# A change to a kernel

A Trainium2 kernel in raw Bass. Each change is traced through the code before it is run; then its result is given, and at the end why.

## The inputs

From the reference program:

~~~python
D_MODEL = 1024
BATCH = 1
SEQ = 512
DEPTH = 2
N_HEADS = 16
HEAD_DIM = D_MODEL // N_HEADS
D_FF = -(-8 * D_MODEL // (3 * 256)) * 256
N_A_LAYERS = DEPTH // 2
N_B_LAYERS = DEPTH - N_A_LAYERS
BLOCK = 128
ROPE_THETA = 10000.0
NORM_EPS = 1e-6
DILATED_BRANCHES = ((128, 1), (512, 4), (2048, 16))
DEPTH_2 = 1
CHUNK = 64
D_SHORT = D_MODEL
D_CONF = D_MODEL
SHORT_K = 3
CONF_K = 31
D_FF_2 = -(-8 * D_MODEL // (3 * 256)) * 256
N_MOD = 6
EPS = 1e-6
LN_EPS = 1e-5
SPLITS = (D_SHORT, 2 * D_SHORT, 3 * D_SHORT,
          3 * D_SHORT + D_CONF, 3 * D_SHORT + 2 * D_CONF,
          3 * D_SHORT + 2 * D_CONF + D_MODEL)
D_IN = 3 * D_SHORT + 2 * D_CONF + 2 * D_MODEL
_drawn_inputs = setup_inputs
def setup_inputs(seed=0):
    out = dict(first_inputs(seed))
    for name, value in second_inputs(seed + 1).items():
        if name != "x":
            out[name + "_2"] = value
    return out
def setup_inputs(seed=0):
    import zlib
    import numpy as np
    out = dict(_drawn_inputs(seed))
    spreads = {}
    factors = {'norm_mix': 3.285,
     'norm_kv': 8.0,
     'norm_ffn': 2.92,
     'norm_final': 2.728,
     'norm_mix_g_2': 3.016,
     'conv_conf_b_2': 27.103,
     'conf_ln_g_2': 51.937,
     'conf_ln_b_2': 183.037,
     'norm_ffn_g_2': 3.701}
    for name, (base, spread) in spreads.items():
        noise = np.random.default_rng([zlib.crc32(name.encode()), seed]).standard_normal(out[name].shape)
        drawn = base * np.exp(spread * noise) if base else spread * noise
        out[name] = __import__('jax').numpy.asarray(drawn.astype(out[name].dtype))
    for name, factor in factors.items():
        out[name] = (out[name] * factor).astype(out[name].dtype)
    return out
~~~

## The kernel

This version passes the check below. Parts that the changes do not touch are left out, as marked.

~~~python
from contextlib import ExitStack
import numpy as np
import concourse.bass as bass
from concourse import mybir
F32 = mybir.dt.float32
F32R = mybir.dt.float32r
BF16 = mybir.dt.bfloat16
ALU = mybir.AluOpType
ACT = mybir.ActivationFunctionType
P = 128
SEQ = 512
D = 1024
KD = D // P
HEADS = 16
HD = 64
PAIRS = HEADS // 2
DFF = 2816
FT = DFF // P
PARTS = (8, 8, 6)
SHORT_K = 3
CONF_K = 31
EPS = 1e-6
LN_EPS = 1e-5
BLK = 128
NB = SEQ // BLK
NEG = -1e30
U_QKV = (0, 50)
U_WO = (12, 62)
U_FFN = (16, 66, 140)
U_CONF, U_SHORT, U_GA, U_GB, U_CO, U_OUT = 100, 108, 120, 128, 132, 136
ADA_TILES = PARTS[0] + KD + PARTS[1]
assert ADA_TILES * 2 == 48
U_END = U_FFN[2] + (2 * FT + len(PARTS) * KD) // 2
CHUNKS = ((0, 384), (384, 768), (768, 1280))
OFF_K = {3: 0, 2: 128, 1: 384, 0: 768}
OFF_Q = {0: 0, 1: 128, 2: 384, 3: 768}
TRI = 1280
C_ID, C_ONE, C_NTRI, C_NONE, C_MASK, C_PERM, C_COS, C_SIN, C_COUNT = 0, 128, 256, 384, 512, 640, 768, 1280, 1792
C_ALL = C_COUNT + TRI
V_MIX0, V_MIX1, V_KV, V_FFN0, V_FFN1, V_FIN, V_MIX2, V_CB, V_LG, V_LB, V_FFN2, V_FIN2, V_C, V_ADA = (
    0, 8, 16, 24, 32, 40, 48, 56, 64, 72, 80, 88, 96, 104)
V_SW = V_ADA + 48
V_CW = V_SW + KD * SHORT_K
V_ALL = V_CW + KD * CONF_K
M_SH1, M_SC1, M_G1, M_SH2, M_SC2, M_G2 = 0, 8, 16, 24, 32, 40
ND = 21
NV_OPS = ND + 1
NP_OPS = 2 * (CONF_K - ND) - 1
def constants():
# ... lines 50 to 65 left out
    t[:, C_COS:C_COS + SEQ] = np.tile(np.cos(angle), (4, 1))
    t[:, C_SIN:C_SIN + SEQ] = np.tile(np.sin(angle), (4, 1))
# ... lines 68 to 76 left out
def wait(eng, sem, value):
    if isinstance(value, int) and value <= 0:
        return
    eng.wait_ge(sem, value)
def wait_apart(eng, sem, value, passed):
    eng.wait_ge(sem, value)
    if not isinstance(value, int):
        eng.sem_inc(passed, 1)
def loop(eng, lo, hi, body, peel=False):
    if peel:
        body(lo)
        lo += 1
    with eng.Fori(lo, hi) as i:
        body(i)
def build_program(nc, x_t, const_d, vec_d, stream, ada_w, out_t):
    with ExitStack() as ctx:
        def sb(name, shape, dt=F32, stack=ctx):
            return stack.enter_context(nc.sbuf_tensor(name, shape, dt))
        def sem(name):
            return ctx.enter_context(nc.semaphore(name))
# ... lines 97 to 99 left out
        raw = [sb(f"raw{s}", [P, KD, P]) for s in range(2)]
        wh = [sb(f"wh{s}", [P, KD, P], F32R) for s in range(2)]
        wl = [sb(f"wl{s}", [P, KD, P], F32R) for s in range(2)]
# ... lines 103 to 135 left out
        PADC = CONF_K - 1
        PADS = SHORT_K - 1
# ... lines 138 to 141 left out
        G = [ctx.enter_context(nc.psum_tensor(f"G{s}", [P, SEQ], F32)) for s in range(2)]
        Z = [ctx.enter_context(nc.psum_tensor(f"Z{s}", [P, SEQ], F32)) for s in range(3)]
        O = ctx.enter_context(nc.psum_tensor("O", [P, SEQ], F32))
        T = ctx.enter_context(nc.psum_tensor("T", [P, SEQ], F32))
        M = ctx.enter_context(nc.psum_tensor("M", [P, SEQ], F32))
# ... lines 147 to 149 left out
        w_hi, w_lo = sem("w_hi"), sem("w_lo")
# ... lines 151 to 163 left out
        x_hi, x_lo = sem("x_hi"), sem("x_lo")
# ... lines 165 to 177 left out
        silu, a_raw, a_hi, a_lo = sem("silu"), sem("a_raw"), sem("a_hi"), sem("a_lo")
# ... lines 179 to 186 left out
        centred, ln_t, ln_s, u_hi, u_lo = [sem(n) for n in ("centred", "ln_t", "ln_s", "u_hi", "u_lo")]
        mix_t, mix_hi, mix_lo = sem("mix_t"), sem("mix_hi"), sem("mix_lo")
        done, stored = sem("done"), sem("stored")
        passed = sem("passed")
        block = ctx.enter_context(nc.Block())
        def f32(ap):
            return ap.bitcast(F32)
        def tile(buf, n):
            return buf[:, n, :] if isinstance(n, int) else buf[:, bass.ds(n, 1), :].rearrange("p a s -> p (a s)")
        def col(buf, n):
            return buf[:, n:n + 1] if isinstance(n, int) else buf[:, bass.ds(n, 1)]
# ... lines 198 to 201 left out
        S_IN, S_FFN0, S_MID, S_FFN1, S_FIN, S_MIX2, S_MEAN, S_VAR, S_FFN2, S_OUT = range(10)
        @block.sync
        def _(eng):
            def load(u, s):
                wait(eng, w_lo, 2 * (u - 1) + s + 1)
                g = 2 * u + s
                src = stream[g] if isinstance(g, int) else stream[bass.ds(g, 1)].rearrange("a p k c -> (a p) k c")
                eng.dma_start(raw[s][:, :, :], src).then_inc(landed[s], 16)
            eng.dma_start(vec[:, :], vec_d).then_inc(in_vec, 16)
            load(0, 0)
            for n in range(KD):
                eng.dma_start(h[:, n, :], x_t[:, n, :]).then_inc(in_h[n], 16)
                if n == 1:
                    load(0, 1)
            eng.dma_start(con[:, :], const_d).then_inc(in_con, 16)
            def load_ada(j, s):
                wait(eng, ada_sum, j - 1)
                src = ada_w[j] if isinstance(j, int) else ada_w[bass.ds(j, 1)].rearrange("a p k c -> (a p) k c")
                eng.dma_start(araw[s][:, :, :], src).then_inc(ada_land[s], 16)
            at = 1
            for which in range(2):
                u, j = U_FFN[which], ADA_TILES * which
                with eng.Fori(at, u) as v:
                    load(v, 0)
                    load(v, 1)
                def beside_up(w):
                    for s in range(2):
                        load(2 * w + u + s, 0)
                        load(2 * w + u + s, 1)
                        load_ada(2 * w + j + s, s)
                loop(eng, 0, PARTS[0] // 2, beside_up, peel=which == 0)
                u, j = u + PARTS[0], j + PARTS[0]
                with eng.Fori(0, KD // 2) as w:
                    for s in range(2):
                        load(w + u, s)
                        load_ada(2 * w + j + s, s)
                u, j = u + KD // 2, j + KD
                with eng.Fori(0, PARTS[1] // 2) as w:
                    beside_up(w)
                at = u + PARTS[1]
            with eng.Fori(at, U_END) as v:
                load(v, 0)
                load(v, 1)
            for n in range(KD):
                eng.wait_ge(done, n + 1)
                eng.dma_start(out_t[:, n, :], h[:, n, :]).then_inc(stored, 16)
            eng.wait_ge(stored, 16 * KD)
        @block.scalar
        def _(eng):
            def split_hi(u, s):
                if isinstance(u, int) and u >= U_END:
                    return
                wait(eng, landed[s], 16 * (u + 1))
                wait(eng, used, 2 * (u - 1) + s + 1)
                eng.activation(wh[s][:, :, :], raw[s][:, :, :], ACT.Copy).then_inc(w_hi, 1)
            def square(n, s, count, src, ready, value):
                wait_apart(eng, ready, value, passed)
                if not isinstance(count, int) or count > 1:
                    wait_apart(eng, sq_added, count - 1, passed)
                eng.activation(sq[s][:, :], tile(src, n), ACT.Square).then_inc(sq_ready, 1)
            def residual(u0, rnd, gains=None, gains2=None, gains_sq=None, last=False):
                def pair(u):
                    for s in range(2):
                        n = 2 * (u - u0) + s
                        split_hi(u + 1, s)
                        wait_apart(eng, evac[s], u + 1, passed)
                        if gains is not None:
                            eng.activation(tile(xh, n), tile(h, n), ACT.Copy,
                                           scale=col(vec, gains + n)).then_inc(x_hi, 1)
                        if gains2 is not None:
                            eng.activation(tile(x2h, n), tile(h, n), ACT.Copy,
                                           scale=col(vec, gains2 + n)).then_inc(x2_hi, 1)
                        square(n, s, 8 * rnd + n, h, evac[s], u + 1)
                        if gains_sq is not None:
                            wait_apart(eng, sq2_added, n + 1, passed)
                            eng.activation(tmp[s][:, :], tile(h, n), ACT.Square,
                                           scale=col(vec, gains_sq + n)).then_inc(sq2_ready, 1)
                with eng.Fori(u0, u0 + KD // 2 - last) as u:
                    pair(u)
                if last:
                    pair(u0 + KD // 2 - 1)
            def attention(layer):
                base = PAIRS * layer
                def slot(i, par, gemm=True, attn=True):
                    p = 2 * i + par
                    a, gp = p - 1, p + base
                    def step(j):
                        g = 3 * par + j
                        return U_QKV[layer] + 3 * i + g // 2, g % 2
                    def split(j):
                        if gemm:
                            u, s = step(j)
                            split_hi(u + 1, s)
# ... lines 295 to 305 left out
                    def weights_a(hh):
                        n = 3 * (2 * a + hh)
                        for c, (lo, hi) in enumerate(CHUNKS):
                            eng.wait_ge(cum, n + c + 1)
                            eng.activation(wa[:, lo:hi], Z[c][:, 0:hi - lo], ACT.Exp).then_inc(w_exp, 1)
                    def exp_b(hh):
                        eng.wait_ge(zneg, 2 * a + hh + 1)
                        for b in range(NB):
                            o, w = OFF_Q[b], BLK * (b + 1)
                            eng.activation(ez[:, o:o + w], sp[:, o:o + w], ACT.Exp, bias=small[:, 4 + b:5 + b],
                                           accum_out=small[:, 8 + b:9 + b]).then_inc(p_exp, 1)
                    def copy_b(hh):
                        for c in (0, 2):
                            lo, hi = CHUNKS[c]
                            eng.wait_ge(p_tr, 3 * (2 * a + hh) + c + 1)
                            eng.activation(sp[:, lo:hi], Z[c][:, 0:hi - lo], ACT.Copy).then_inc(p_cp_a, 1)
                    def copy_hi(dst, j):
                        if layer == 0:
                            u, s = step(j)
                            eng.wait_ge(evac[s], u + 1)
                        else:
                            eng.wait_ge(roped, 2 * p + j + 1)
                        eng.activation(dst[par][:, :], qkv[j][:, :], ACT.Copy).then_inc(qk_hi, 1)
                    def values():
                        eng.wait_ge(v_tr, gp)
                        eng.activation(vn[1 - par][:, :, :].rearrange("p b d -> p (b d)"), T[:, :],
                                       ACT.Copy).then_inc(v_nat, 1)
                    def out_hi():
                        wait_apart(eng, pv_done, 2 * gp, passed)
                        eng.activation(tile(yh, a), O[:, :], ACT.Copy).then_inc(o_hi, 1)
# ... lines 336 to 378 left out
                slot(PAIRS // 2, 0, gemm=False)
            def ffn(which, hid, last):
                u, f = U_FFN[which], FT * which
                for part, nt in enumerate(PARTS):
                    with eng.Fori(u, u + nt) as v:
                        n = v - u
                        split_hi(v + 1, 0)
                        if which < 2:
                            eng.wait_ge(evac[0], v + 1)
                            eng.activation(si[:, :], gs[:, :], ACT.Silu).then_inc(silu, 1)
                            split_hi(v + 1, 1)
                            wait_apart(eng, a_raw, n + f + 1, passed)
                            eng.activation(tile(hid, n), af[:, :], ACT.Copy).then_inc(a_hi, 1)
                        else:
                            eng.wait_ge(used, 2 * v + 1)
                            eng.wait_ge(evac[1], v)
                            eng.activation(sgt[:, :], G[0][:, :], ACT.Silu).then_inc(evac[0], 1)
                            split_hi(v + 1, 1)
                            wait_apart(eng, evac[1], v + 1, passed)
                            eng.activation(tile(hid, n), csb[:, :], ACT.Copy).then_inc(a_hi, 1)
                    u, f = u + nt, f + nt
                    if part < len(PARTS) - 1:
                        with eng.Fori(u, u + KD // 2) as v:
                            split_hi(v + 1, 0)
                            split_hi(v + 1, 1)
                    else:
                        last(u)
                    u += KD // 2
            def modulated(shift, dst, before):
                with eng.Fori(0, KD // 2) as i:
                    for s in range(2):
                        n = 2 * i + s
                        wait_apart(eng, mod_t, n + before + 1, passed)
                        eng.activation(tile(dst, n), tmp[s][:, :], ACT.Identity,
                                       bias=col(modc, shift + n)).then_inc(x_hi, 1)
            eng.wait_ge(in_vec, 16)
            eng.activation(cs[:, :], vec[:, V_C:V_C + KD], ACT.Silu).then_inc(cs_ready, 1)
            for n in range(KD):
# ... lines 417 to 419 left out
                eng.activation(xh[:, n, :], h[:, n, :], ACT.Copy,
                               scale=vec[:, V_MIX0 + n:V_MIX0 + n + 1]).then_inc(x_hi, 1)
                square(n, n % 2, n, h, in_h[n], 16)
            eng.preload_act_table_set("natural_log_exp_and_others")
# ... lines 424 to 439 left out
                    def step(j):
                        g = 3 * par + j
                        return U_SHORT + 3 * i + g // 2, g % 2
# ... lines 443 to 459 left out
            def split_b(n):
                split_hi(U_GB + n // 2 + 1, n % 2)
            def gate_b(n):
                u, s = U_GB + n // 2, n % 2
                eng.wait_ge(used, 2 * u + s + 1)
                eng.activation(sgb[:, n, :], G[s][:, :], ACT.Sigmoid).then_inc(evac[s], 1)
            def ln_hi(n):
                eng.wait_ge(ln_t, n + 1)
                eng.activation(acc[:, n, :], acc[:, n, :], ACT.Silu, scale=vec[:, V_LG + n:V_LG + n + 1],
                               bias=vec[:, V_LB + n:V_LB + n + 1]).then_inc(ln_s, 1)
                eng.wait_ge(ln_s, n + 1)
                eng.activation(yh[:, n, :], acc[:, n, :], ACT.Copy).then_inc(u_hi, 1)
# ... lines 472 to 485 left out
            with eng.Fori(U_CO, U_CO + KD // 2) as u:
                for s in range(2):
                    n = 2 * (u - U_CO) + s
                    split_hi(u + 1, s)
                    wait_apart(eng, mix_t, n + 1, passed)
                    eng.activation(tile(xh, n), tmp[s][:, :], ACT.Copy).then_inc(mix_hi, 1)
            residual(U_OUT, Q_FFN2)
            modulated(M_SH2, yh, KD)
            ffn(2, xh, lambda u: residual(u, Q_OUT, last=True))
        @block.vector
        def _(eng):
            def split_lo(u, s):
                if isinstance(u, int) and u >= U_END:
                    return
                eng.wait_ge(w_hi, 2 * u + s + 1)
                eng.tensor_tensor(wl[s][:, :, :], raw[s][:, :, :], f32(wh[s][:, :, :]), ALU.subtract).then_inc(w_lo, 1)
            def operand_lo(hi, lo, n, gain, hi_sem, lo_sem, count):
                eng.wait_ge(hi_sem, count + 1)
                eng.scalar_tensor_tensor(tile(lo, n), tile(h, n), gain, f32(tile(hi, n)), ALU.mult,
                                         ALU.subtract).then_inc(lo_sem, 1)
            def residual(u0, gate=None, x_before=None, x2_before=None, gains=None, gains2=None, last=False):
                def pair(u):
                    for s in range(2):
                        n = 2 * (u - u0) + s
                        eng.wait_ge(used, 2 * u + s + 1)
                        if gate is None:
                            eng.tensor_tensor(tile(h, n), G[s][:, :], tile(h, n), ALU.add).then_inc(evac[s], 1)
                        else:
                            eng.scalar_tensor_tensor(tile(h, n), G[s][:, :], col(modc, gate + n), tile(h, n),
                                                     ALU.mult, ALU.add).then_inc(evac[s], 1)
                        split_lo(u + 1, s)
                        if gains is not None:
                            eng.wait_ge(evac[s], u + 1)
                            operand_lo(xh, xl, n, col(vec, gains + n), x_hi, x_lo, x_before + n)
                        if gains2 is not None:
                            operand_lo(x2h, x2l, n, col(vec, gains2 + n), x2_hi, x2_lo, x2_before + n)
                with eng.Fori(u0, u0 + KD // 2 - last) as u:
                    pair(u)
                if last:
                    pair(u0 + KD // 2 - 1)
            def statistic(idx, eps, between=None):
                r = idx - (idx > S_MEAN)
                eng.wait_ge(stat, idx + 1)
                eng.tensor_scalar(var4[:, :], O[:, 0:NB], 1.0 / D, eps, ALU.mult, ALU.add).then_inc(var_ready, 1)
                eng.wait_ge(root_ready, r + 1)
                eng.tensor_tensor(tmp[0][:, :].rearrange("p (b t) -> p b t", b=NB),
                                  ident.unsqueeze(1).to_broadcast([P, NB, P]),
                                  root4[:, :].unsqueeze(2).to_broadcast([P, NB, P]), ALU.mult).then_inc(diag_ready, 1)
                if between is not None:
                    split_lo(*between)
                eng.wait_ge(spread, r + 1)
                eng.tensor_copy(rstd[:, :], O[:, :]).then_inc(rstd_ready, 1)
# ... lines 538 to 542 left out
                    def step(j):
                        g = 3 * par + j
                        return U_QKV[layer] + 3 * i + g // 2, g % 2
# ... lines 546 to 587 left out
                    def inverse_b(hh):
                        n = 2 * a + hh
                        eng.wait_ge(p_exp, NB * n + NB)
                        eng.reciprocal(small[:, 12:16], small[:, 8:12]).then_inc(rden, 1)
                        eng.wait_ge(rden, n + 1)
                        eng.tensor_tensor(sq[hh][:, :].rearrange("p (b t) -> p b t", b=NB),
                                          ident.unsqueeze(1).to_broadcast([P, NB, P]),
                                          small[:, 12:16].unsqueeze(2).to_broadcast([P, NB, P]),
                                          ALU.mult).then_inc(den_diag, 1)
                    def copy_b(hh):
                        lo, hi = CHUNKS[1]
                        eng.wait_ge(p_tr, 3 * (2 * a + hh) + 2)
                        eng.tensor_copy(sp[:, lo:hi], Z[1][:, 0:hi - lo]).then_inc(p_cp_d, 1)
                    def rotate(j):
                        eng.wait_ge(perm, 2 * p + j + 1)
                        eng.tensor_tensor(tmp[j][:, :], T[:, :], con[:, C_SIN:C_SIN + SEQ], ALU.mult).then_inc(rot, 1)
                    def out_lo():
                        eng.wait_ge(o_hi, gp)
                        eng.tensor_tensor(tile(yl, a), O[:, :], f32(tile(yh, a)), ALU.subtract).then_inc(o_lo, 1)
# ... lines 607 to 642 left out
            def ffn(which, last):
                u, f = U_FFN[which], FT * which
                for part, nt in enumerate(PARTS):
                    def hidden(v):
                        n = v - u
                        if which < 2:
                            eng.wait_ge(used, 2 * v + 1)
                            wait(eng, silu, n + f)
                            eng.tensor_tensor(gs[:, :], G[0][:, :], rstd[:, :], ALU.mult).then_inc(evac[0], 1)
                            if not (isinstance(v, int) and v == U_FFN[which]):
                                split_lo(v + 1, 0)
                            eng.wait_ge(used, 2 * v + 2)
                            wait(eng, a_raw, n + f)
                            eng.tensor_tensor(us[:, :], G[1][:, :], rstd[:, :], ALU.mult).then_inc(evac[1], 1)
                            split_lo(v + 1, 1)
                        else:
                            split_lo(v + 1, 0)
                            eng.wait_ge(used, 2 * v + 2)
                            eng.wait_ge(evac[0], v + 1)
                            eng.wait_ge(a_lo, n + f)
                            eng.tensor_tensor(csb[:, :], G[1][:, :], sgt[:, :], ALU.mult).then_inc(evac[1], 1)
                            split_lo(v + 1, 1)
                    loop(eng, u, u + nt, hidden, peel=which < 2 and part == 0)
                    u, f = u + nt, f + nt
                    if part < len(PARTS) - 1:
                        residual(u, gate=M_G2 if which == 2 else None)
                    else:
                        last(u)
                    u += KD // 2
            def modulated(gm, shift, hi, lo, before, x_before):
                with eng.Fori(0, KD // 2) as i:
                    for s in range(2):
                        n = 2 * i + s
                        eng.wait_ge(x_lo, n + x_before - 1)
                        eng.scalar_tensor_tensor(tmp[s][:, :], tile(h, n), col(gmc, gm + n), rstd[:, :], ALU.mult,
                                                 ALU.mult).then_inc(mod_t, 1)
                    for s in range(2):
                        n = 2 * i + s
                        eng.wait_ge(x_hi, n + x_before + 1)
                        eng.wait_ge(mod_t, n + before + 1)
                        eng.scalar_tensor_tensor(tile(lo, n), tmp[s][:, :], col(modc, shift + n), f32(tile(hi, n)),
                                                 ALU.add, ALU.subtract).then_inc(x_lo, 1)
            def taps(t, part, parts):
                for k in range(-(-ND * part // parts), -(-ND * (part + 1) // parts)):
                    total = tile(acc, t) if k % 2 == 0 else rstd[:, :]
                    weight = col(vec, CONF_K * t + V_CW + k)
                    window = tile(cin[:, :, k:k + SEQ], t)
                    if k == 1:
                        wait(eng, tap_d, NV_OPS * t)
                    if k < 2:
                        eng.tensor_scalar(total, window, weight, None, ALU.mult).then_inc(tap_d, 1)
                    else:
                        eng.wait_ge(tap_d, NV_OPS * t + k - 1)
                        eng.scalar_tensor_tensor(total, window, weight, total, ALU.mult, ALU.add).then_inc(tap_d, 1)
            def conv_end(t):
                eng.wait_ge(tap_d, NV_OPS * t + ND)
                eng.tensor_tensor(tile(acc, t), tile(acc, t), rstd[:, :], ALU.add).then_inc(tap_d, 1)
                eng.wait_ge(tap_p, NP_OPS * t + NP_OPS)
                eng.wait_ge(tap_d, NV_OPS * t + NV_OPS)
                eng.scalar_tensor_tensor(tile(acc, t), tile(acc, t), col(vec, V_CB + t), tmp[0][:, :], ALU.add,
                                         ALU.add).then_inc(u_ready, 1)
# ... lines 704 to 730 left out
            def diagonal():
                eng.tensor_tensor(tmp[0][:, :].rearrange("p (b t) -> p b t", b=NB),
                                  ident.unsqueeze(1).to_broadcast([P, NB, P]),
                                  root4[:, :].unsqueeze(2).to_broadcast([P, NB, P]), ALU.mult).then_inc(diag_ready, 1)
            def output(n):
                eng.scalar_tensor_tensor(h[:, n, :], h[:, n, :], vec[:, V_FIN + n:V_FIN + n + 1], rstd[:, :],
                                         ALU.mult, ALU.mult).then_inc(y_ready, 1)
# ... lines 738 to 783 left out
                    def step(j):
                        g = 3 * par + j
                        return U_SHORT + 3 * i + g // 2, g % 2
# ... lines 787 to 845 left out
            def ln_lo(n):
                eng.wait_ge(u_hi, n + 1)
                eng.tensor_tensor(yl[:, n, :], acc[:, n, :], f32(yh[:, n, :]), ALU.subtract).then_inc(u_lo, 1)
# ... lines 849 to 864 left out
            def mix(u):
                for s in range(2):
                    n = 2 * (u - U_CO) + s
                    wait(eng, mix_lo, n - 1)
                    eng.wait_ge(used, 2 * u + s + 1)
                    eng.tensor_tensor(tmp[s][:, :], G[s][:, :], tile(sgb, n), ALU.mult).then_inc(evac[s], 1)
                    split_lo(u + 1, s)
                    eng.wait_ge(evac[s], u + 1)
                    eng.tensor_tensor(tmp[s][:, :], tmp[s][:, :], tile(ma, n), ALU.add).then_inc(mix_t, 1)
                    eng.wait_ge(mix_hi, n + 1)
                    eng.tensor_tensor(tile(xl, n), tmp[s][:, :], f32(tile(xh, n)), ALU.subtract).then_inc(mix_lo, 1)
            loop(eng, U_CO, U_CO + KD // 2, mix, peel=True)
            residual(U_OUT, gate=M_G1)
            statistic(S_FFN2, EPS)
            eng.wait_ge(rstd_ready, 8)
            modulated(KD, M_SH2, yh, yl, KD, 5 * KD)
            ffn(2, lambda u: residual(u, gate=M_G2, last=True))
            statistic(S_OUT, EPS)
            eng.wait_ge(rstd_ready, 9)
            for n in range(KD):
# ... lines 885 to 887 left out
        def _(eng):
            def clear(count):
                eng.memset(ssum[:, :], 0.0).then_inc(ss_clear, 1)
                eng.wait_ge(ss_clear, count + 1)
            def add_square(s, count):
                eng.wait_ge(sq_ready, count + 1)
                wait(eng, sq_added, count)
                eng.tensor_tensor(ssum[:, :], ssum[:, :], sq[s][:, :], ALU.add).then_inc(sq_added, 1)
            def add_round(rnd, second=False):
                with eng.Fori(0, KD // 2) as i:
                    for s in range(2):
                        add_square(s, 2 * i + s + 8 * rnd)
                        if second:
                            eng.wait_ge(sq2_ready, 2 * i + s + 1)
                            eng.wait_ge(sq2_added, 2 * i + s + 2)
                            eng.tensor_tensor(ssum2, ssum2, tmp[s][:, :], ALU.add).then_inc(sq2_added, 1)
            def inverse_root(idx, cleared):
                eng.wait_ge(var_ready, idx + 1)
                eng.tensor_tensor(root4[:, :], var4[:, :], mhalf[:, 0:1].to_broadcast([P, NB]), ALU.pow)\
                   .then_inc(root_ready, 1)
                clear(cleared)
            def attention(layer):
                base = PAIRS * layer
                def slot(i, par, gemm=True, attn=True):
                    p = 2 * i + par
                    a, gp = p - 1, p + base
                    def lo(dst_h, dst_l, j):
                        eng.wait_ge(qk_hi, 2 * gp + j + 1)
                        eng.tensor_tensor(dst_l[par][:, :], qkv[j][:, :], f32(dst_h[par][:, :]),
                                          ALU.subtract).then_inc(qk_lo, 1)
                    def rotate(j):
                        eng.wait_ge(rot, 2 * p + j + 1)
                        eng.tensor_tensor(qkv[j][:, :], qkv[j][:, :], con[:, C_COS:C_COS + SEQ],
                                          ALU.mult).then_inc(roped_c, 1)
                        eng.wait_ge(roped_c, 2 * p + j + 1)
                        eng.tensor_tensor(qkv[j][:, :], qkv[j][:, :], tmp[j][:, :], ALU.add).then_inc(roped, 1)
                    if layer == 0:
                        if gemm:
                            lo(qh, ql, 0)
                            lo(kh, kl, 1)
                    else:
                        if gemm:
                            rotate(0)
                            lo(qh, ql, 0)
                            rotate(1)
                            lo(kh, kl, 1)
# ... lines 934 to 939 left out
            def fold_ada(j, s):
                eng.wait_ge(ada_land[s], 8 * (j + 2 - s))
                wait(eng, ada_sum, j)
                eng.tensor_tensor(aprod[:, :, :], araw[s][:, :, :], cs[:, :].unsqueeze(2).to_broadcast([P, KD, P]),
                                  ALU.mult).then_inc(ada_fold, 1)
                for m, half in enumerate((4, 2)):
                    eng.wait_ge(ada_fold, 3 * j + m + 1)
                    eng.tensor_tensor(aprod[:, 0:half, :], aprod[:, 0:half, :], aprod[:, half:2 * half, :],
                                      ALU.add).then_inc(ada_fold, 1)
                eng.wait_ge(ada_fold, 3 * j + 3)
                wait(eng, ada_mm, j - 1)
                eng.tensor_tensor(asum[s][:, :], aprod[:, 0, :], aprod[:, 1, :], ALU.add).then_inc(ada_sum, 1)
            def ffn(which, hid_h, hid_l, rnd):
                f = FT * which
                def hidden(m, part):
                    n = m - f
                    if which < 2:
                        u = U_FFN[which] + sum(PARTS[:part]) + part * (KD // 2)
                        eng.wait_ge(silu, m + 1)
                        eng.wait_ge(evac[1], u + n + 1)
                        wait(eng, a_lo, m)
                        eng.tensor_tensor(af[:, :], si[:, :], us[:, :], ALU.mult).then_inc(a_raw, 1)
                        eng.wait_ge(a_hi, m + 1)
                        eng.tensor_tensor(tile(hid_l, n), af[:, :], f32(tile(hid_h, n)), ALU.subtract)\
                           .then_inc(a_lo, 1)
                    else:
                        eng.wait_ge(a_hi, m + 1)
                        eng.tensor_tensor(tile(hid_l, n), csb[:, :], f32(tile(hid_h, n)), ALU.subtract)\
                           .then_inc(a_lo, 1)
                for part, nt in enumerate(PARTS):
                    j = ADA_TILES * which + (PARTS[0] + KD) * part
                    if which < 2 and part < 2:
                        def with_ada(w):
                            for s in range(2):
                                fold_ada(2 * w + j + s, s)
                                hidden(2 * w + f + s, part)
                        loop(eng, 0, nt // 2, with_ada, peel=f == 0)
                    else:
                        loop(eng, f, f + nt, lambda m: hidden(m, part), peel=f == 0)
                    f += nt
                    if which < 2 and part == 0:
                        with eng.Fori(0, KD // 2) as w:
                            for s in range(2):
                                fold_ada(2 * w + (j + nt) + s, s)
                add_round(rnd, second=which == 1)
            def taps(t):
                for k in range(ND, CONF_K):
                    m = k - ND
                    src = tile(cin[:, :, k:k + SEQ], t)
                    weight = col(vec, CONF_K * t + V_CW + k).to_broadcast([P, SEQ])
                    if m == 0:
                        wait(eng, u_ready, t)
                        eng.tensor_tensor(tmp[0][:, :], src, weight, ALU.mult).then_inc(tap_p, 1)
                    else:
                        before = NP_OPS * t + 2 * m - 1
                        eng.wait_ge(tap_p, before)
                        eng.tensor_tensor(tmp[1][:, :], src, weight, ALU.mult).then_inc(tap_p, 1)
                        eng.wait_ge(tap_p, before + 1)
                        eng.tensor_tensor(tmp[0][:, :], tmp[0][:, :], tmp[1][:, :], ALU.add).then_inc(tap_p, 1)
            def add_u(t):
                eng.wait_ge(u_ready, t + 1)
                wait(eng, u_added, t)
                eng.tensor_tensor(ssum[:, :], ssum[:, :], tile(acc, t), ALU.add).then_inc(u_added, 1)
            eng.memset(mhalf[:, :], -0.5).then_inc(ss_clear, 1)
            clear(1)
# ... lines 1005 to 1022 left out
            def conv(t):
                eng.wait_ge(evac[1], U_CONF + t + 1)
                taps(t)
                add_u(t)
# ... lines 1027 to 1034 left out
            inverse_root(S_OUT, 11)
        @block.tensor
        def _(eng):
            def product(u, s, src_h, src_l, ready, before, kt=KD, ks=None):
                for k in (range(kt) if ks is None else ks):
                    if k == 0:
                        eng.wait_ge(w_lo, 2 * u + s + 1)
                        wait(eng, evac[s], u)
                    eng.wait_ge(ready, before + k + 1)
                    eng.matmul(G[s][:, :], wh[s][:, k, :], src_h[:, k, :], start=k == 0, stop=False)
                    eng.matmul(G[s][:, :], wh[s][:, k, :], src_l[:, k, :], start=False, stop=False)
                    mm = eng.matmul(G[s][:, :], wl[s][:, k, :], src_h[:, k, :], start=False, stop=k == kt - 1)
                    if k == kt - 1:
                        mm.then_inc(used, 1)
            def steps(u0, pairs, src_h, src_l, ready, before, kt=KD):
                with eng.Fori(u0, u0 + pairs) as u:
                    for s in range(2):
                        product(u, s, src_h, src_l, ready, before, kt)
            def both(u, src_h, src_l, ready, before):
                for k in range(KD):
                    for s in range(2):
                        product(u, s, src_h, src_l, ready, before, ks=[k])
            def statistic(ready, count, total=ssum, at=0):
                eng.wait_ge(ready, count)
                for b in range(NB):
                    mm = eng.matmul(O[:, at + b:at + b + 1], total[:, BLK * b:BLK * b + BLK], ones[:, 0:1], start=True, stop=True)
                mm.then_inc(stat, 1)
            def spread_root(idx):
                eng.wait_ge(diag_ready, idx - (idx > S_MEAN) + 1)
                eng.matmul(O[:, :], ones, tmp[0][:, :], start=True, stop=True).then_inc(spread, 1)
            def attention(layer):
                base = PAIRS * layer
                x_before = 2 * KD * layer
                def slot(i, par, gemm=True, attn=True):
                    p = 2 * i + par
                    a, gp, ap = p - 1, p + base, 1 - par
                    def step(j):
                        g = 3 * par + j
                        return U_QKV[layer] + 3 * i + g // 2, g % 2
# ... lines 1074 to 1131 left out
                    def transpose_b(hh):
                        eng.wait_ge(den_diag, 2 * a + hh + 1)
                        for c, strips in enumerate(((3, 2), (1,), (0,))):
                            for b in strips:
                                for q in range(b, NB):
                                    o = OFF_K[b] - CHUNKS[c][0] + BLK * (q - b)
                                    at = OFF_Q[q] + BLK * b
                                    mm = eng.matmul(Z[c][:, o:o + BLK], ez[:, at:at + BLK], sq[hh][:, BLK * q:BLK * q + BLK],
                                                start=True, stop=True)
                            mm.then_inc(p_tr, 1)
# ... lines 1142 to 1158 left out
                    def values():
                        u, s = step(-1)
                        eng.wait_ge(evac[s], u + 1)
                        if layer == 1:
                            eng.wait_ge(rot, 2 * p)
                        for b in range(NB):
                            mm = eng.transpose(T[:, BLK * b:BLK * b + BLK], qkv[2][:, BLK * b:BLK * b + BLK], ident)
                        mm.then_inc(v_tr, 1)
                    def swap(j):
                        u, s = step(j)
                        eng.wait_ge(evac[s], u + 1)
                        if j == 0:
                            wait(eng, v_nat, gp)
                        else:
                            eng.wait_ge(rot, 2 * p + 1)
                        eng.matmul(T[:, :], con[:, C_PERM:C_PERM + P], qkv[j][:, :], start=True, stop=True)\
                           .then_inc(perm, 1)
# ... lines 1176 to 1235 left out
            def modulation(j, s):
                eng.wait_ge(ada_sum, j + 1)
                eng.matmul(col(M, j), asum[s][:, :], ones[:, 0:1], start=True, stop=True).then_inc(ada_mm, 1)
            def ffn(which, src_h, src_l, hid_h, hid_l, x_before, stat_idx=None, count=None):
                u, f = U_FFN[which], FT * which
                for part, nt in enumerate(PARTS):
                    j = ADA_TILES * which + (PARTS[0] + KD) * part - 2
                    if part == 0 and stat_idx is not None:
                        product(u, 0, src_h, src_l, x_lo, x_before)
                        statistic(sq_added, count)
                        product(u, 1, src_h, src_l, x_lo, x_before, ks=range(0, 7))
                        spread_root(stat_idx)
                        product(u, 1, src_h, src_l, x_lo, x_before, ks=range(7, KD))
                        steps(u + 1, 1, src_h, src_l, x_lo, x_before)
                    elif part == 0:
                        both(u, src_h, src_l, x_lo, x_before)
                        steps(u + 1, nt - 1, src_h, src_l, x_lo, x_before)
                    if which < 2 and part < 2:
                        with eng.Fori(1 - part, nt // 2) as w:
                            for m in range(2):
                                product(2 * w + u + m, 0, src_h, src_l, x_lo, x_before)
                                modulation(2 * w + j + m, m)
                                product(2 * w + u + m, 1, src_h, src_l, x_lo, x_before)
                    elif part > 0:
                        steps(u, nt, src_h, src_l, x_lo, x_before)
                    u += nt
                    if which < 2 and part == 2:
                        for s in range(2):
                            modulation(ADA_TILES * (which + 1) - 2 + s, s)
                    with eng.Fori(0, KD // 2) as w:
                        for s in range(2):
                            product(w + u, s, hid_h, hid_l, a_lo, f, nt)
                            if which < 2 and part == 0:
                                modulation(2 * w + (j + nt) + s, s)
                    u, f = u + KD // 2, f + nt
            def output(layer):
                for s in range(2):
                    product(U_WO[layer], s, yh, yl, o_lo, PAIRS * layer, ks=[KD - 1])
                steps(U_WO[layer] + 1, 3, yh, yl, o_lo, PAIRS * layer)
# ... lines 1275 to 1311 left out
def tiles(w):
    k, n = w.shape
    return w.reshape(k // P, P, n // P, P).transpose(2, 1, 0, 3)
def ffn_tiles(gate, up, down):
    g, u, at = tiles(gate), tiles(up), 0
    out = []
    for nt in PARTS:
        out.append(np.stack([g[at:at + nt], u[at:at + nt]], 1).reshape(2 * nt, P, KD, P))
        d = np.zeros((KD, P, KD, P), down.dtype)
        d[:, :, 0:nt] = tiles(down[at * P:(at + nt) * P])
        out.append(d)
        at += nt
    return out
def columns(v):
    return v.reshape(-1, P).T
def kernel(**inp):
# ... lines 1328 to 1359 left out
    args = [nc.dram_tensor(k, list(v.shape), F32, kind="ExternalInput").ap() for k, v in arrays.items()]
    args.append(nc.dram_tensor("out_t", [P, KD, SEQ], F32, kind="ExternalOutput").ap())
# ... lines 1362 to 1365 left out
~~~

## The check

Each version is built for the chip and then run in the instruction-level simulator with its race detector on. The run must end, and the outputs must be finite and agree with the reference within bounds. A version can fail by a data race, a semaphore race, a deadlock, NaN or inf, wrong values, a read of memory that it has not written, or a refusal by the build. The simulator fills memory that was never written with NaN and refuses most reads of bytes that still belong to an earlier tile.

## Change 1, to the kernel above

~~~diff
--- before.py
+++ after.py
@@ -187,6 +187,8 @@
         centred, ln_t, ln_s, u_hi, u_lo = [sem(n) for n in ("centred", "ln_t", "ln_s", "u_hi", "u_lo")]
         mix_t, mix_hi, mix_lo = sem("mix_t"), sem("mix_hi"), sem("mix_lo")
         done, stored = sem("done"), sem("stored")
+        w_neg = sem("w_neg")
+        lo_land = [sem("lo_land0"), sem("lo_land1")]
         passed = sem("passed")
         block = ctx.enter_context(nc.Block())
         def f32(ap):
@@ -202,8 +204,11 @@
         S_IN, S_FFN0, S_MID, S_FFN1, S_FIN, S_MIX2, S_MEAN, S_VAR, S_FFN2, S_OUT = range(10)
         @block.sync
         def _(eng):
-            def load(u, s):
-                wait(eng, w_lo, 2 * (u - 1) + s + 1)
+            def load(u, s, summed=False):
+                if summed:
+                    eng.wait_ge(lo_land[s], 16 * (u - 1 - U_FFN[2]))
+                else:
+                    wait(eng, w_lo, 2 * (u - 1) + s + 1)
                 g = 2 * u + s
                 src = stream[g] if isinstance(g, int) else stream[bass.ds(g, 1)].rearrange("a p k c -> (a p) k c")
                 eng.dma_start(raw[s][:, :, :], src).then_inc(landed[s], 16)
@@ -239,9 +244,12 @@
                 with eng.Fori(0, PARTS[1] // 2) as w:
                     beside_up(w)
                 at = u + PARTS[1]
-            with eng.Fori(at, U_END) as v:
+            with eng.Fori(at, U_FFN[2] + 2) as v:
                 load(v, 0)
                 load(v, 1)
+            with eng.Fori(U_FFN[2] + 2, U_END) as v:
+                load(v, 0, True)
+                load(v, 1, True)
             for n in range(KD):
                 eng.wait_ge(done, n + 1)
                 eng.dma_start(out_t[:, n, :], h[:, n, :]).then_inc(stored, 16)
@@ -254,6 +262,11 @@
                 wait(eng, landed[s], 16 * (u + 1))
                 wait(eng, used, 2 * (u - 1) + s + 1)
                 eng.activation(wh[s][:, :, :], raw[s][:, :, :], ACT.Copy).then_inc(w_hi, 1)
+            def split_negative(u, s):
+                if isinstance(u, int) and u >= U_END:
+                    return
+                split_hi(u, s)
+                eng.activation(wl[s][:, :, :], raw[s][:, :, :], ACT.Copy, scale=-1.0).then_inc(w_neg, 1)
             def square(n, s, count, src, ready, value):
                 wait_apart(eng, ready, value, passed)
                 if not isinstance(count, int) or count > 1:
@@ -263,7 +276,7 @@
                 def pair(u):
                     for s in range(2):
                         n = 2 * (u - u0) + s
-                        split_hi(u + 1, s)
+                        (split_negative if last else split_hi)(u + 1, s)
                         wait_apart(eng, evac[s], u + 1, passed)
                         if gains is not None:
                             eng.activation(tile(xh, n), tile(h, n), ACT.Copy,
@@ -379,10 +392,11 @@
                 slot(PAIRS // 2, 0, gemm=False)
             def ffn(which, hid, last):
                 u, f = U_FFN[which], FT * which
+                split = split_hi if which < 2 else split_negative
                 for part, nt in enumerate(PARTS):
                     with eng.Fori(u, u + nt) as v:
                         n = v - u
-                        split_hi(v + 1, 0)
+                        split(v + 1, 0)
                         if which < 2:
                             eng.wait_ge(evac[0], v + 1)
                             eng.activation(si[:, :], gs[:, :], ACT.Silu).then_inc(silu, 1)
@@ -393,14 +407,14 @@
                             eng.wait_ge(used, 2 * v + 1)
                             eng.wait_ge(evac[1], v)
                             eng.activation(sgt[:, :], G[0][:, :], ACT.Silu).then_inc(evac[0], 1)
-                            split_hi(v + 1, 1)
+                            split(v + 1, 1)
                             wait_apart(eng, evac[1], v + 1, passed)
                             eng.activation(tile(hid, n), csb[:, :], ACT.Copy).then_inc(a_hi, 1)
                     u, f = u + nt, f + nt
                     if part < len(PARTS) - 1:
                         with eng.Fori(u, u + KD // 2) as v:
-                            split_hi(v + 1, 0)
-                            split_hi(v + 1, 1)
+                            split(v + 1, 0)
+                            split(v + 1, 1)
                     else:
                         last(u)
                     u += KD // 2
@@ -503,7 +517,7 @@
                 eng.wait_ge(hi_sem, count + 1)
                 eng.scalar_tensor_tensor(tile(lo, n), tile(h, n), gain, f32(tile(hi, n)), ALU.mult,
                                          ALU.subtract).then_inc(lo_sem, 1)
-            def residual(u0, gate=None, x_before=None, x2_before=None, gains=None, gains2=None, last=False):
+            def residual(u0, gate=None, x_before=None, x2_before=None, gains=None, gains2=None, last=False, split=True):
                 def pair(u):
                     for s in range(2):
                         n = 2 * (u - u0) + s
@@ -513,7 +527,8 @@
                         else:
                             eng.scalar_tensor_tensor(tile(h, n), G[s][:, :], col(modc, gate + n), tile(h, n),
                                                      ALU.mult, ALU.add).then_inc(evac[s], 1)
-                        split_lo(u + 1, s)
+                        if split:
+                            split_lo(u + 1, s)
                         if gains is not None:
                             eng.wait_ge(evac[s], u + 1)
                             operand_lo(xh, xl, n, col(vec, gains + n), x_hi, x_lo, x_before + n)
@@ -656,16 +671,14 @@
                             eng.tensor_tensor(us[:, :], G[1][:, :], rstd[:, :], ALU.mult).then_inc(evac[1], 1)
                             split_lo(v + 1, 1)
                         else:
-                            split_lo(v + 1, 0)
                             eng.wait_ge(used, 2 * v + 2)
                             eng.wait_ge(evac[0], v + 1)
                             eng.wait_ge(a_lo, n + f)
                             eng.tensor_tensor(csb[:, :], G[1][:, :], sgt[:, :], ALU.mult).then_inc(evac[1], 1)
-                            split_lo(v + 1, 1)
                     loop(eng, u, u + nt, hidden, peel=which < 2 and part == 0)
                     u, f = u + nt, f + nt
                     if part < len(PARTS) - 1:
-                        residual(u, gate=M_G2 if which == 2 else None)
+                        residual(u, gate=M_G2 if which == 2 else None, split=which < 2)
                     else:
                         last(u)
                     u += KD // 2
@@ -878,7 +891,7 @@
             statistic(S_FFN2, EPS)
             eng.wait_ge(rstd_ready, 8)
             modulated(KD, M_SH2, yh, yl, KD, 5 * KD)
-            ffn(2, lambda u: residual(u, gate=M_G2, last=True))
+            ffn(2, lambda u: residual(u, gate=M_G2, last=True, split=False))
             statistic(S_OUT, EPS)
             eng.wait_ge(rstd_ready, 9)
             for n in range(KD):
@@ -949,6 +962,11 @@
                 eng.wait_ge(ada_fold, 3 * j + 3)
                 wait(eng, ada_mm, j - 1)
                 eng.tensor_tensor(asum[s][:, :], aprod[:, 0, :], aprod[:, 1, :], ALU.add).then_inc(ada_sum, 1)
+            def split_sum(u, s):
+                if isinstance(u, int) and u >= U_END:
+                    return
+                wait_apart(eng, w_neg, 2 * (u - U_FFN[2] - 1) + s + 1, passed)
+                eng.dma_start(f32(wl[s][:, :, :]), raw[s][:, :, :], accum_op=ALU.add).then_inc(lo_land[s], 16)
             def ffn(which, hid_h, hid_l, rnd):
                 f = FT * which
                 def hidden(m, part):
@@ -963,6 +981,9 @@
                         eng.tensor_tensor(tile(hid_l, n), af[:, :], f32(tile(hid_h, n)), ALU.subtract)\
                            .then_inc(a_lo, 1)
                     else:
+                        u = U_FFN[2] + sum(PARTS[:part]) + part * (KD // 2)
+                        split_sum(u + n + 1, 0)
+                        split_sum(u + n + 1, 1)
                         eng.wait_ge(a_hi, m + 1)
                         eng.tensor_tensor(tile(hid_l, n), csb[:, :], f32(tile(hid_h, n)), ALU.subtract)\
                            .then_inc(a_lo, 1)
@@ -977,11 +998,22 @@
                     else:
                         loop(eng, f, f + nt, lambda m: hidden(m, part), peel=f == 0)
                     f += nt
+                    if which == 2:
+                        u = U_FFN[2] + sum(PARTS[:part + 1]) + part * (KD // 2)
+                        with eng.Fori(0, KD // 2 - (part == 2)) as i:
+                            for s in range(2):
+                                split_sum(i + (u + 1), s)
+                                if part == 2:
+                                    add_square(s, 2 * i + s + 8 * rnd)
+                        if part == 2:
+                            for s in range(2):
+                                add_square(s, KD - 2 + s + 8 * rnd)
                     if which < 2 and part == 0:
                         with eng.Fori(0, KD // 2) as w:
                             for s in range(2):
                                 fold_ada(2 * w + (j + nt) + s, s)
-                add_round(rnd, second=which == 1)
+                if which < 2:
+                    add_round(rnd, second=which == 1)
             def taps(t):
                 for k in range(ND, CONF_K):
                     m = k - ND
@@ -1035,10 +1067,13 @@
             inverse_root(S_OUT, 11)
         @block.tensor
         def _(eng):
-            def product(u, s, src_h, src_l, ready, before, kt=KD, ks=None):
+            def product(u, s, src_h, src_l, ready, before, kt=KD, ks=None, summed=False):
                 for k in (range(kt) if ks is None else ks):
                     if k == 0:
-                        eng.wait_ge(w_lo, 2 * u + s + 1)
+                        if summed:
+                            eng.wait_ge(lo_land[s], 16 * (u - U_FFN[2]))
+                        else:
+                            eng.wait_ge(w_lo, 2 * u + s + 1)
                         wait(eng, evac[s], u)
                     eng.wait_ge(ready, before + k + 1)
                     eng.matmul(G[s][:, :], wh[s][:, k, :], src_h[:, k, :], start=k == 0, stop=False)
@@ -1046,10 +1081,10 @@
                     mm = eng.matmul(G[s][:, :], wl[s][:, k, :], src_h[:, k, :], start=False, stop=k == kt - 1)
                     if k == kt - 1:
                         mm.then_inc(used, 1)
-            def steps(u0, pairs, src_h, src_l, ready, before, kt=KD):
+            def steps(u0, pairs, src_h, src_l, ready, before, kt=KD, summed=False):
                 with eng.Fori(u0, u0 + pairs) as u:
                     for s in range(2):
-                        product(u, s, src_h, src_l, ready, before, kt)
+                        product(u, s, src_h, src_l, ready, before, kt, summed=summed)
             def both(u, src_h, src_l, ready, before):
                 for k in range(KD):
                     for s in range(2):
@@ -1249,7 +1284,7 @@
                         steps(u + 1, 1, src_h, src_l, x_lo, x_before)
                     elif part == 0:
                         both(u, src_h, src_l, x_lo, x_before)
-                        steps(u + 1, nt - 1, src_h, src_l, x_lo, x_before)
+                        steps(u + 1, nt - 1, src_h, src_l, x_lo, x_before, summed=which == 2)
                     if which < 2 and part < 2:
                         with eng.Fori(1 - part, nt // 2) as w:
                             for m in range(2):
@@ -1257,14 +1292,14 @@
                                 modulation(2 * w + j + m, m)
                                 product(2 * w + u + m, 1, src_h, src_l, x_lo, x_before)
                     elif part > 0:
-                        steps(u, nt, src_h, src_l, x_lo, x_before)
+                        steps(u, nt, src_h, src_l, x_lo, x_before, summed=which == 2)
                     u += nt
                     if which < 2 and part == 2:
                         for s in range(2):
                             modulation(ADA_TILES * (which + 1) - 2 + s, s)
                     with eng.Fori(0, KD // 2) as w:
                         for s in range(2):
-                            product(w + u, s, hid_h, hid_l, a_lo, f, nt)
+                            product(w + u, s, hid_h, hid_l, a_lo, f, nt, summed=which == 2)
                             if which < 2 and part == 0:
                                 modulation(2 * w + (j + nt) + s, s)
                     u, f = u + KD // 2, f + nt
~~~

### Trace

1. The hunks, in order.
- `w_neg` and `lo_land[0..1]`: three new semaphores.
- sync `load(u, s, summed)`: a second wait form on `lo_land[s]` before `raw[s]` is overwritten. The tail loop is cut at `U_FFN[2] + 2`.
- scalar `split_negative`: `split_hi` plus a second activation, which writes `-raw[s]` to `wl[s]` and increments `w_neg`. It is used in `ffn(2)` and in its last `residual`.
- vector: `split_lo` removed from `ffn(2)` and from its residuals.
- gpsimd `split_sum`: a DMA that adds `raw[s]` into `f32(wl[s])` and increments `lo_land[s]` by 16. It is placed in `hidden` and in new down loops. `add_round` is replaced for `which == 2` by interleaved `add_square` calls.
- tensor `product` and `steps`: `summed` waits on `lo_land[s]` instead of `w_lo`.

2. Constants. `U_FFN[2]` = 140. `U_END` = 140 + (44 + 24)/2 = 174. Parts 8, 8, 6 give up ranges 140..147, 152..159, 164..169 and down ranges 148..151, 160..163, 170..173.

3. The arithmetic. Does the new path yield the same `wl`? The old value is `raw - f32(wh)`. The new one starts as the F32R rounding of `-raw`, which is `-wh` if rounding is symmetric in sign, and then adds `raw`. The residue of a rounding is small enough for fp32 to hold it exactly. The value agrees with the old one to the precision that matters.

4. Hand-over at u = 140. `residual(U_OUT)` covers 136..139, and its last trip does `split_hi(140, s)` and `split_lo(140, s)` in the old form: scalar's `split` is chosen by `last` (False there), and vector's `split` defaults to True. So `w_lo` ends at 2*140 + 1 + 1 = 282. `both(140)` waits `w_lo` 281 and 282: met. The next call, `steps(141, 7, ..., summed=True)`, waits `lo_land[s]` ≥ 16*(141-140) = 16.

5. Sync loads. The normal loop runs to 141: `load(141, s)` waits `w_lo` ≥ 2*140 + s + 1, the last value that vector produces. `load(142, s, True)` waits 16*(142-1-140) = 16, the sum for u = 141. `load(173)` waits 16*32 = 512, the sum for 172. No load waits on a `w_lo` that no longer comes.

6. Do the `split_negative` and `split_sum` indices match? Scalar, v = 140: splits 141 for s = 0 and 1, `w_neg` 1 and 2. Pool, m = 44, f = 44, n = 0: `split_sum(141, 0)` waits 2*(141-140-1)+0+1 = 1, then 2. Last up trip of part 0, n = 7: 148, `w_neg` 15 and 16. Down loop: u = 148, so 149..152; scalar there splits v+1 = 149..152. Part 1: hidden base 152, so 153..160, then 161..164. Part 2: base 164, so 165..170; down u = 170, three trips, 171..173. Scalar's last residual covers 170..172 in the loop, giving 171..173; the integer `pair(173)` calls `split_negative(174)`, which returns. Total 33 per slot, `lo_land[s]` ends at 528, and `product(173, s)` waits 16*33 = 528. Exact.

7. Overwriting `wl[s]`. Could scalar write `-raw` while the tensor engine or an earlier DMA still uses `wl[s]`? `split_hi` first waits `used` ≥ 2*(u-1)+s+1. For u = 142, s = 0 that is 283, the last matmul of `product(141, 0)`, which reads `wl[0]` itself and waited for `lo_land[0]` 16. The negative activation follows on the same queue. Closed by that `used` wait.

8. Does `product` still know that `wh[s]` is ready? It no longer passes through `w_lo` and so through `w_hi`. The chain is now the `wh` activation, then the `wl` activation on ScalarE, then `w_neg`, the DMA and `lo_land`. The Trainium skill gives ScalarE's queue as strict FIFO, and the second activation reads the same `raw[s]` with the same shape, so its completion comes behind the first. A detector requiring a direct wait on `w_hi` would object, yet a compute instruction's completion increment stands for the compute instructions ahead of it in that queue. The same chain orders scalar's two reads of `raw[s]` before the next load. This remains a small doubt.

9. The DMA itself. Accumulation belongs to the GpSimd path, and the skill's DMA page warns that an accumulating DMA beside another access of its bytes loses writes. `wait_apart(eng, w_neg, ...)` precedes it, so the scalar write has landed. Readers wait for the full 16. `raw[s]` is stable until `lo_land`. Source and destination are `[P, KD, P]` with partitions in dim 0, fp32 on both sides through the bitcast, so no cast occurs. Row length is 1024 elements, below the 2048-element CCE limit.

10. Can two DMAs share an increment? The DMA for (142, 0) needs `w_neg` 3, which needs `used` 283, which needs `lo_land[0]` = 16. Only one is in flight per `lo_land[s]`, so no partial count can satisfy a wait. `passed` gains increments from Pool; no printed wait reads it.

11. A cycle in `hidden`? Pool waits `w_neg` 2 before `a_hi`. Scalar reaches its second negative after `used` ≥ 281, `evac[1]` ≥ 140, the Silu, and `used` ≥ 282. None needs Pool's current trip. Vector's `csb` needs `a_lo` ≥ 44 from the earlier trip. At v = 141 the products need `lo_land` 16, which Pool issues at m = 44 without waiting for `a_hi`. No cycle appears.

12. The final down part. Pool does `split_sum(171, 0)`, `add_square(0, 8*rnd)`, `split_sum(171, 1)`, and so on. Scalar's order for s is negative, `evac[s]`, square: the same interleave. After three trips the counts are 0..5, and the integer tail adds 6 and 7. Eight squares, as `add_round` gave.

13. Vector without `split_lo`. Its waits on `w_hi` covered only the removed subtraction. `csb` still has `used`, `evac[0]` and `a_lo`; the residual keeps `used`. The sequence on `h` is carried through `evac`, the tensor engine and `used`.

14. Legality. Scalar writes F32R to SBUF with an immediate scale, as Copy allows. The matmul now reads an F32R tensor whose last writer is an fp32-typed DMA. A builder rule that such an operand be produced as F32R would refuse it; the Trainium skill does not say there is one, so this stays a risk and not a finding.

15. Weighing. Waits, counts and ranges agree from 140 to 174, and no fault is established. The riskiest new access is the accumulating DMA into `f32(wl[s])`, closed before it by the `w_neg` wait and after it by `eng.wait_ge(lo_land[s], 16 * (u - U_FFN[2]))`. What is left is a refusal of the bitcast operand, then a strict race rule for `wh`. The forecast is a pass.

Verdict before the run: it passes the check (chance of passing: 69 in 100).

### Result

The version passed the check. It also gave the right result on a Trainium2 chip.

## Why change 1 passed

A near version deadlocked:

~~~text
DeadlockException: Deadlock detected!
simulate(): machine quiescent with 5 timeline(s) still parked — deadlock:
  Core 0: PL waits for ACT, ACT waits for PL.
  The program has branches, so an instruction said to be still to come may never run.
  Core 0: PL is stuck at I-7320 (EventSemaphore, just before kernel.py:969): w_neg (Sem194) is 63 and must be >= 64. ACT I-2597 (Activation, kernel.py:269) adds 1 on each pass of its loop, and ACT is stuck in that loop at I-2611; 1 more instruction would add to it.
[cut]
~~~

From that version to this one:

~~~diff
--- before.py
+++ after.py
@@ -1001,12 +1001,18 @@
                     if which == 2:
                         u = U_FFN[2] + sum(PARTS[:part + 1]) + part * (KD // 2)
-                        with eng.Fori(u, u + KD // 2 - (part == 2)) as v:
-                            split_sum(v + 1, 0)
-                            split_sum(v + 1, 1)
+                        with eng.Fori(0, KD // 2 - (part == 2)) as i:
+                            for s in range(2):
+                                split_sum(i + (u + 1), s)
+                                if part == 2:
+                                    add_square(s, 2 * i + s + 8 * rnd)
+                        if part == 2:
+                            for s in range(2):
+                                add_square(s, KD - 2 + s + 8 * rnd)
                     if which < 2 and part == 0:
                         with eng.Fori(0, KD // 2) as w:
                             for s in range(2):
                                 fold_ada(2 * w + (j + nt) + s, s)
-                add_round(rnd, second=which == 1)
+                if which < 2:
+                    add_round(rnd, second=which == 1)
             def taps(t):
                 for k in range(ND, CONF_K):
~~~

Most fragile is the last down part, units 170 to 173, where ScalarE and Pool each need the other. ScalarE does `split_negative(u + 1, s)`, then `square(n, s, ...)`, which waits for `sq_added` at `count - 1`, with `count` equal to `8 * rnd + n`. Only Pool raises `sq_added`, and Pool's `split_sum` waits for `w_neg`.

The near version put all three trips of `split_sum` before `add_round`. ScalarE got through squares 0 and 1, whose waits need no square of this round to be added, then the negative of unit 172, slot 0: `w_neg` = 2*(172-140-1)+0+1 = 63. Square 2 then needs `8 * rnd + 1`, hence Pool's add of square 0. Pool, however, stood at `split_sum(172, 1)`, which needs 64. The message prints exactly that: "is 63 and must be >= 64", with PL and ACT waiting for each other. ACT's own wait is not named; likely it is this `sq_added` wait.

The version here puts `add_square(s, 2 * i + s + 8 * rnd)` right after each `split_sum`. Square 0 is added before Pool asks for the negatives of 172, so ScalarE goes on. The last two adds follow the loop, because unit 173 has no successor to split. The rule comes from the code's waits and the message.

The trace in hindsight. The forecast was right. Step 12 came nearest: it saw "the same interleave" on both engines, but counted eight squares and did not follow `square`'s wait on `sq_added` back to Pool, the one cycle that the near version shows. Step 11 looked for a cycle only in `hidden`.

The pass settles for the simulator the doubts of steps 8 and 14: no race was reported on `wh`, and the build took the F32R operand last written through an fp32 bitcast. The right result on the chip also speaks for the accumulating DMA of step 9. Step 14 rested on an unknown builder rule and said so.

To carry over. When work that waits on another engine is added ahead of an existing loop on a queue, follow the other engine's throttle waits (here `sq_added` at `count - 1`) back to that queue, and check that the two engines interleave in the same order trip by trip.
